# A change to a kernel

A Trainium2 kernel in raw Bass. Each change is traced through the code before it is run; then its result is given, and at the end why.

## The inputs

From the reference program:

~~~python
D_MODEL = 1024
BATCH = 1
SEQ = 256
DEPTH = 4
N_MIXERS = 3
N_A = (DEPTH + 2) // 3
N_B = (DEPTH + 1) // 3
N_C = DEPTH // 3
EPS = 1e-6
GM_CHUNK = 128
GM_GROUPS = 8
GM_INNER = 2 * D_MODEL
GM_GROUP_DIM = GM_INNER // GM_GROUPS
MLA_HEADS = 8
MLA_Q_RANK = D_MODEL // 4
MLA_KV_RANK = D_MODEL // 8
MLA_NOPE = 128
MLA_ROPE = 64
MLA_V = 128
ROPE_THETA = 10000.0
ATTN_BLOCK = 128
HG_HEADS = 8
HG_DK = 128
HG_DV = D_MODEL // HG_HEADS
HG_CHUNK = 64
FF_DIM = 2816
CONV_W = 3
DEPTH_2 = 2
D_MIX = D_MODEL
GROUP_DIM = 64
W_A = D_MIX // 4
W_SSD = D_MIX // 2
W_CONF = D_MIX - W_A - W_SSD
A_CONV = 3
SSD_HEAD_DIM = 64
SSD_HEADS = W_SSD // SSD_HEAD_DIM
SSD_GROUPS = 2
SSD_STATE = 128
SSD_CONV = 4
SSD_CHUNK = 128
SSD_XBC = W_SSD + 2 * SSD_GROUPS * SSD_STATE
CONF_KERNEL = 31
IN_COLS = 3 * W_A + W_SSD + SSD_XBC + SSD_HEADS + 2 * W_CONF
D_FF = ((8 * D_MODEL // 3 + 127) // 128) * 128
N_EXPERTS = 8
TOP_K = 2
D_FF_EXPERT = 7 * D_MODEL // 2
MOE_BLOCK = 128
EPS_2 = 1e-5
def setup_inputs(seed=0):
    out = dict(first_inputs(seed))
    for name, value in second_inputs(seed + 1).items():
        if name != "x":
            out[name + "_2"] = value
    return out
def setup_inputs(seed=0):
    import zlib
    import numpy as np
    out = dict(_drawn_inputs(seed))
    spreads = {}
    factors = {'conf_ln_g_2': 3.507,
     'conf_ln_b_2': 4.223,
     'norm_final_2': 8.125,
     'mla_q_norm_g': 3.006,
     'ssd_norm_w_2': 3.172,
     'norm_ffn_2': 2.934}
    for name, (base, spread) in spreads.items():
        noise = np.random.default_rng([zlib.crc32(name.encode()), seed]).standard_normal(out[name].shape)
        drawn = base * np.exp(spread * noise) if base else spread * noise
        out[name] = __import__('jax').numpy.asarray(drawn.astype(out[name].dtype))
    for name, factor in factors.items():
        out[name] = (out[name] * factor).astype(out[name].dtype)
    return out
~~~

## The kernel

This version passes the check below. Parts that the changes do not touch are left out, as marked.

~~~python
from contextlib import ExitStack
import concourse.bass as bass
from concourse import mybir
import numpy as np
F32 = mybir.dt.float32
I32 = mybir.dt.int32
ALU = mybir.AluOpType
ACT = mybir.ActivationFunctionType
AX_X = mybir.AxisListType.X
P = 128
TOK = 256
D = 1024
KD = D // P
# ... lines 14 to 17 left out
GM_INNER, GM_GROUPS = 2048, 8
KG = GM_INNER // P
HEADS = 8
Q_RANK, KV_RANK, NOPE, ROPE = 256, 128, 128, 64
# ... lines 22 to 24 left out
SSD_HEADS, SSD_GROUPS = 8, 2
CONF_KERNEL = 31
# ... lines 27 to 50 stand in the diff
NEG = -1e30
RING = 4
# ... lines 53 to 57 left out
FIRST_PARTS = [(0, 2), (2, 4), (4, 6), (6, 7), (7, 8)]
SLABS = {
    "gm_in": (2 * GM_INNER // 256, 16), "gm_out": (8, 16),
    "mla_a": (3, 16), "mla_qb": (2, 16), "mla_kvb": (1, 16), "mla_o": (4, 16),
    "hg_in": (16, 16), "hg_o": (4, 16), "ff_up": (KF, 16), "ff_down": (16, KF // 2),
# ... lines 63 to 72 stand in the diff
    return RANK_UNITS[r] if isinstance(r, int) and r < RANKS else LOOP_UNITS
# ... lines 74 to 77 left out
        bank, held, n = {}, {}, 0
        for step in [None] + list(expert_order()) + ["end"]:
# ... lines 80 to 98 left out
        self.slots, self.units, self.part_count, self.side = slot, made, parts, n
# ... lines 100 to 120 left out
def column_layout():
    at, n = {}, 0
# ... lines 123 to 130 left out
    ]:
        at[name] = n
        n += cols
    return at, n
# ... lines 135 to 142 stand in the diff
    def __init__(self, sem):
        self.sem = sem
        self.seen = {}
        self.made = 0
    def tick(self):
        self.made += 1
        return self.sem
    def own(self, eng):
        eng.wait_ge(self.sem, self.made)
    def wait(self, eng, n=1):
        self.seen[eng] = self.seen.get(eng, 0) + n
        eng.wait_ge(self.sem, self.seen[eng])
    def now(self, eng):
        return self.seen.get(eng, 0)
    def skip(self, eng, n):
        self.seen[eng] = self.seen.get(eng, 0) + n
def build(nc, ins, out, stages=STAGES):
    order = program_order(stages)
    first_slab, n = {}, 0
    for sec in order:
        first_slab[sec] = n
        n += SLABS[sec[0]][0]
    with ExitStack() as ctx:
        def sb(name, shape, dt=F32):
            return ctx.enter_context(nc.sbuf_tensor(name, shape, dt))
        def sem(name):
            return ctx.enter_context(nc.semaphore(name))
        ring = sb("ring", [P, RING, SLAB_TILES * P])
        X = sb("X", [P, KD, TOK])
        HT = sb("HT", [P, 2 * KD, TOK])
        H, T = HT[:, 0:KD, :], HT[:, KD:2 * KD, :]
        C = sb("C", [P, 4, 2, TOK])
        A = sb("A", [P, 32, TOK])
        B = sb("B", [P, 64, TOK])
        R = sb("R", [P, TOK])
        S = sb("S", [P, 2, TOK])
        dg = sb("dg", [P, 2, P])
        UW = sb("UW", [P, KD * (TOK + 4) + 2 * GM_GROUPS * P])
# ... lines 181 to 185 left out
        vec = sb("vec", [P, NCOL])
        con = sb("con", [P, NCONST])
# ... lines 188 to 194 left out
        passes = sb("passes", [P, 7, ENTRIES + 1])
        plan_i = sb("plan_i", [P, ENTRIES + 1], I32)
        ps = [ctx.enter_context(nc.psum_tensor(f"ps{i}", [P, 512], F32)) for i in range(8)]
# ... lines 198 to 200 left out
        ones = con[:, CONST["ones"]:CONST["ones"] + P]
        fold = con[:, CONST["fold"]:CONST["fold"] + P]
        mean = con[:, CONST["mean"]:CONST["mean"] + P]
        ones_wide = con[:, CONST["ones"]:CONST["ones"] + TOK]
        def V(name, i=0, n=1):
            return vec[:, COL[name] + i:COL[name] + i + n]
# ... lines 207 to 222 left out
        slab_done = sem("slab_done")
        pe_done = Count(sem("pe_done"))
# ... lines 225 to 227 left out
        dve_step = Count(sem("dve_step"))
        act_done = Count(sem("act_done"))
# ... lines 230 to 233 left out
        sq_ready = Count(sem("sq_ready"))
# ... lines 235 to 263 left out
        g_ready = Count(sem("g_ready"))
# ... lines 265 to 270 stand in the diff
        gate_done = sem("gate_done")
        h_made = sem("h_made")
        h_turned = sem("h_turned")
        side_done = sem("side_done")
        side_taken = sem("side_taken")
        gates_put = sem("gates_put")
        put_done = sem("put_done")
        y_done = sem("y_done")
# ... lines 279 to 332 left out
        place = B[:, 20, :].rearrange("p (t c) -> p t c", t=2)
        gplace = [B[:, 21, :].rearrange("p (t c) -> p t c", t=2), dtw[:, :].rearrange("p (t c) -> p t c", t=2)]
        gplace_t = [B[:, 22, :], R[:, :]]
        y_slot = [B[:, 24:28, :].rearrange("p a c -> p (a c)"), cact[:, :]]
# ... lines 337 to 361 stand in the diff
            if isinstance(r, int):
# ... lines 363 to 368 left out
        def slots_before(r, c):
            if isinstance(r, int):
                return counts.slot[r, c]
            return r * SLOTS + (UP_SLOTS if c == "down" else sum(n for n, _ in UP_CHUNKS[:c]))
        def side_before(r):
            return r * LOOP_SIDE + (counts.side - RANKS * LOOP_SIDE)
# ... lines 375 to 380 stand in the diff
            n = SLABS[name][0]
# ... lines 382 to 384 left out
        before, total = {}, dict(freed)
# ... lines 386 to 398 left out
        slabs_before_moe = n
        @block.sync
        def _(sp):
# ... lines 402 to 407 left out
            for k in range(KD):
                sp.dma_start(B[:, 8 * k:8 * k + 8, :].rearrange("p (q a) t -> p q (a t)", q=2), first_pairs[k])\
                  .then_inc(ada_first[k], 16)
                lo, hi = FIRST_PARTS[parts]
# ... lines 412 to 416 left out
            for name, use in order:
# ... lines 418 to 426 left out
                if g0 == 0:
                    sp.dma_start(flat_c, src[RING]).then_inc(w_ready[0], 16)
                    for b in range(1, RING):
                        sp.wait_ge(slab_done, b + 1)
                        sp.dma_start(ring[:, b, 0:tiles * P], src[RING + b]).then_inc(w_ready[b], 16)
                    sp.dma_start(wsbs[:, :], ins["spatial"][:, 0, :]).then_inc(spatial_ready, 16)
                    sp.dma_start(vec[:, VEC_FIRST:NCOL], ins["vectors"][:, VEC_FIRST:NCOL]).then_inc(vec_rest, 16)
                    s = 2 * RING
                rounds = (n - s) // RING
                if rounds > 1:
                    with sp.Fori(0, rounds) as i:
                        for b in range(RING):
                            g = g0 + s + b
                            sp.wait_ge(slab_done, i * RING + (g - RING + 1))
                            sp.dma_start(ring[:, g % RING, 0:tiles * P],
                                         src[i * RING + (use * n + s + b)]).then_inc(w_ready[g % RING], 16)
                    s += rounds * RING
                if g0 == 0:
                    sp.dma_start(con[:, CONST_FIRST:NCONST], ins["constants"][:, CONST_FIRST:NCONST]).then_inc(con_rest, 16)
                    sp.dma_start(posi[:, :], ins["positions"]).then_inc(positions_ready, 16)
                for t in range(s, n):
                    g = g0 + t
# ... lines 449 to 454 stand in the diff
                for j in range(count):
                    n = first + j
# ... lines 457 to 475 stand in the diff
                e = sp.value_load(plan_i[0:1, bass.ds(r, 1)], min_val=0, max_val=EXPERTS - 1)
                for c in (0, 1, 2, 3, "down"):
                    slots(r, c, e)
            h_ready.wait(sp, h_total - KD)
            for m in range(4):
                h_ready.wait(sp, 2)
                sp.dma_start(out[:, 2 * m:2 * m + 2, :], H[:, 2 * m:2 * m + 2, :]).then_inc(out_done, 16)
            sp.wait_ge(out_done, 64)
        @block.gpsimd
        def _(pool):
            pool.wait_ge(slab_done, RING)
# ... lines 487 to 491 left out
            for i in range(DEPTH - 1):
                pool.wait_ge(slab_done, first_slab[("ff_up", i)])
# ... lines 494 to 501 left out
        def _(pe):
# ... lines 503 to 863 left out
            def hybrid(i):
# ... lines 865 to 964 left out
                for m in range(4):
# ... lines 966 to 968 left out
                    for j in range(2):
                        bank = ps[7][:, 0:TOK] if m == 3 and j else ps[m][:, j * TOK:(j + 1) * TOK]
                        for n, k in enumerate([2, 3, 4, 5, 0, 1, 6, 7]):
                            if m == 0 and j == 0:
                                if k in (2, 0):
                                    y_made.wait(pe)
# ... lines 975 to 981 stand in the diff
            def moe(_):
# ... lines 983 to 988 left out
                last.then_inc(pe_done.sem, 1)
                banks_back("moe")
                summed(5)
                def token_rows(t):
# ... lines 993 to 1008 stand in the diff
                        pe.wait_ge(moe_ready[n % BUFFERS], 16 * (n // BUFFERS + 1))
                    else:
                        pe.wait_ge(moe_ready[n % BUFFERS], r * (16 * SLOTS // BUFFERS) + 16 * (n // BUFFERS + 1))
                def bank_back(kind, which, part):
                    pe.wait_ge(side_taken, counts.needs[kind, which, part])
                def gather(r, loop=False):
                    nu = LOOP_UNITS if loop else units_of(r)
                    pe.wait_ge(put_done, r + 1)
# ... lines 1017 to 1029 left out
                def flip(b, r=None):
# ... lines 1031 to 1039 left out
                def scatter(b, r=None):
# ... lines 1041 to 1045 left out
                    for m in range(4):
# ... lines 1047 to 1055 left out
                        last.then_inc(side_done, 1)
# ... lines 1057 to 1065 left out
                def up(r, c):
                    nu, loop = units_of(r), not isinstance(r, int)
                    hg = gathered[1] if loop else gathered[tokens_of[r]]
                    slots, width = UP_CHUNKS[c]
                    per = KD // slots
                    n = sum(k for k, _ in UP_CHUNKS[:c]) if loop else counts.slot[r, c]
                    for j in range(slots):
                        slot_ready(r, n)
                        slot = slot_of[n % BUFFERS]
# ... lines 1075 to 1080 stand in the diff
                                pe.wait_ge(h_made, made_before(r, c - 1) + (u + 1))
                            elif j == 0 and not loop and counts.bank_made[r, c][u]:
# ... lines 1083 to 1097 left out
                def down(r):
                    nu, loop = units_of(r), not isinstance(r, int)
# ... lines 1100 to 1145 left out
        def _(act):
            af = nc.scalar.activation
            ends = []
            def step(ins):
                ins.then_inc(act_step.tick(), 1)
                act_step.own(act)
# ... lines 1152 to 1337 left out
            def hgrn(_):
# ... lines 1339 to 1406 left out
                for b in range(4):
                    pe_done.wait(act)
                    ins = af(B[:, 16 + 2 * b:18 + 2 * b, :].rearrange("p a t -> p (a t)"), ps[4 + b][:, :], ACT.Ln,
                             bias=eps[:, 0:1], scale=1.0 / P)
                step(ins)
                for b in range(4):
                    af(B[:, 16 + 2 * b:18 + 2 * b, :], B[:, 16 + 2 * b:18 + 2 * b, :], ACT.Exp, scale=-0.5)\
                        .then_inc(act_done.tick(), 1)
                pair_out(15, ACT.Silu, B[:, 30:32, :].rearrange("p a t -> p (a t)"))
            def hybrid(i):
                sec, g0 = ("hy_in", i), first_slab[("hy_in", i)]
                d0 = before[sec]["dve"]
                def last_taps(t, k0):
                    act.wait_ge(slab_done, g0 + t + 1)
                    for j in range(2):
                        w = COL["conv_ssd"] + (i * 8 + k0 + j) * 5
                        ins = af(B[:, 4 + k0 + j, :], ps[t % 4][:, j * TOK:(j + 1) * TOK], ACT.Identity,
                                 bias=vec[:, w + 4:w + 5], scale=vec[:, w + 3:w + 4])
                    ins.then_inc(tap_ready.tick(), 1)
                def decays(q):
# ... lines 1427 to 1433 stand in the diff
                step(af(B[:, 20, :], B[:, 20, :], ACT.Exp))
                af(small[:, 0:1], V("a_log", i), ACT.Exp)
                af(B[:, 20, :], B[:, 20, :], ACT.Ln, bias=ones[:, 0:1]).then_inc(act_done.tick(), 1)
                last_taps(2, 4)
                pe_act.wait(act)
                af(B[:, 22:24, :].rearrange("p a t -> p (a t)"), ps[4][:, :], ACT.Copy).then_inc(act_done.tick(), 1)
                last_taps(3, 6)
                act.wait_ge(free_dve, d0 + 3)
                af(B[:, 16:20, :], B[:, 8:12, :], ACT.Silu).then_inc(act_pe.tick(), 1)
# ... lines 1443 to 1449 left out
                af(B[:, 12:16, :], B[:, 4:8, :], ACT.Silu).then_inc(act_pe.tick(), 1)
# ... lines 1451 to 1455 left out
                af(small[:, 24:28], ps[4][:, 0:4], ACT.Sqrt, bias=eps[:, 1:2], scale=D / 256)\
                    .then_inc(act_done.tick(), 1)
# ... lines 1458 to 1460 left out
                af(small[:, 28:30], ps[7][:, 0:2], ACT.Sqrt, bias=eps[:, 1:2], scale=D / W_CONF)\
# ... lines 1462 to 1475 stand in the diff
                ins.then_inc(act_pe.tick(), 1)
                dve_act.wait(act)
                af(small[:, 40:42], small[:, 38:40], ACT.Exp).then_inc(act_done.tick(), 1)
                def gates(r, c):
                    nu, width = units_of(r), UP_CHUNKS[c][1]
                    for u in range(nu):
                        if u == nu - 1:
                            act.wait_ge(moe_used, slots_before(r, c) + UP_CHUNKS[c][0])
                        else:
                            act.wait_ge(up_done, parts_before(r, c) + (u + 1))
                        af(gate_buf[u][:, 0:width // 2], ps[u][:, 0:width // 2], ACT.Silu).then_inc(gate_done, 1)
                def rows(r):
                    nu, loop = units_of(r), not isinstance(r, int)
                    bank0, at = (4, 0) if loop else (y_bank[r], batch_at(r))
                    dst = y_slot[0 if loop else flip_of[batch_of[r]]]
                    act.wait_ge(moe_used, slots_before(r, "down") + DOWN_SLOTS)
                    for g in range(4):
                        for u in range(nu):
# ... lines 1494 to 1505 stand in the diff
                    for c in range(len(UP_CHUNKS)):
# ... lines 1507 to 1512 left out
        def _(dve):
            tt, ts, stt = nc.vector.tensor_tensor, nc.vector.tensor_scalar, nc.vector.scalar_tensor_tensor
            def step(ins):
                ins.then_inc(dve_step.tick(), 1)
                dve_step.own(dve)
            def wide(ap, n):
                return ap.rearrange("p (o t) -> p o t", o=1).to_broadcast([P, n, TOK])
# ... lines 1520 to 1534 stand in the diff
            def times_gain(k, n, gain):
                for t in range(k, k + n):
                    ins = ts(X[:, t, :], X[:, t, :], vec[:, gain + t:gain + t + 1], None, ALU.mult)
# ... lines 1538 to 1553 left out
            def residual(sec, per_bank, gated, nxt, between=lambda m: None, gain=None):
                g0 = first_slab[sec]
                def add(m, k, n, bank):
                    if gated:
                        for j in range(n):
                            ins = stt(out=X[:, k + j, :], in0=bank[:, j * TOK:(j + 1) * TOK],
                                      scalar=gcol[:, k + j:k + j + 1], in1=X[:, k + j, :], op0=ALU.mult, op1=ALU.add)
                    else:
# ... lines 1562 to 1575 stand in the diff
                        gather_squares(2 * m, 2, 1)
# ... lines 1577 to 1582 left out
                    half_done.wait(dve)
# ... lines 1584 to 1591 stand in the diff
                    step(gather_squares(6, 1, 1))
# ... lines 1593 to 1595 left out
                add(3, 7, 1, ps[7]).then_inc(free_dve, 1)
# ... lines 1597 to 1604 stand in the diff
                    tt(S[:, 1, :], S[:, 1, :], T[:, 6, :], ALU.add).then_inc(sq_ready.tick(), 1)
                if ahead and nxt[0] != "moe":
                    u_tiles(nxt, 7, 1)
            def first_values(sec, shifted):
                step(nc.vector.tensor_copy(R[:, :], ps[6][:, TOK:512]))
                dve.wait_ge(slab_done, first_slab[sec] + 1)
# ... lines 1611 to 1620 left out
            def norm(kind, i):
# ... lines 1622 to 1635 left out
                for k in range(KD):
                    to = T if shift is not None else H
# ... lines 1638 to 1879 left out
            def hgrn(_):
# ... lines 1881 to 1958 left out
                def finish(b):
                    act_done.wait(dve)
# ... lines 1961 to 1973 left out
            def hybrid(i):
# ... lines 1975 to 1977 left out
                def conf_taps(n):
                    for d in range(tap[0], tap[0] + n):
# ... lines 1980 to 1989 stand in the diff
                            step(ins)
# ... lines 1991 to 2003 left out
                def differences(q):
                    pe_dve.wait(dve)
                    for h in (2 * q, 2 * q + 1):
                        b = ps[5 + 2 * (h % 2)]
                        ts(hy_l[:, h, 0:TOK], b[:, 0:TOK], hy_cols[:, 2, h:h + 1], 0.0, ALU.subtract, ALU.min)
                        ins = ts(hy_l[:, h, TOK:384], b[:, P:TOK], hy_cols[:, 3, h:h + 1], 0.0, ALU.subtract, ALU.min)
# ... lines 2010 to 2016 stand in the diff
                    diagonals(dg[:, :, :], 2, small[:, 24:26]).then_inc(diag_made.tick(), 1)
# ... lines 2018 to 2028 left out
                act_done.wait(dve)
# ... lines 2030 to 2035 left out
                act_done.wait(dve)
# ... lines 2037 to 2076 left out
                act_done.wait(dve)
                step(nc.vector.reciprocal(small[:, 24:28], small[:, 24:28]))
                diagonals(mla_dg, 4, small[:, 24:28]).then_inc(dve_pe.tick(), 1)
# ... lines 2080 to 2086 stand in the diff
                pe_dve.wait(dve)
# ... lines 2088 to 2092 left out
                act_done.wait(dve)
# ... lines 2094 to 2100 left out
                for d in range(3):
# ... lines 2102 to 2117 stand in the diff
                residual(("hy_out", i), 1, False, ("moe", 1) if i else ("swiglu", 0))
            def moe(_):
                lg, eq, one, two, l2, gt = [rt[:, n, :, :] for n in range(6)]
                m1, m2, pick = small[:, 32:34], small[:, 34:36], small[:, 36:38]
                prior = con[:, CONST["prior"]:CONST["prior"] + EXPERTS]
                prior = prior.rearrange("p (o e) -> p o e", o=1).to_broadcast([P, 2, EXPERTS])
# ... lines 2124 to 2132 left out
                pe_done.wait(dve)
                step(nc.vector.tensor_copy(lg, ps[4][:, 0:16].rearrange("p (t e) -> p t e", t=2)))
# ... lines 2135 to 2141 stand in the diff
                tt(small[:, 38:40], m2, m1, ALU.subtract)
                experts = con[:, CONST["expert"]:CONST["expert"] + EXPERTS]
# ... lines 2144 to 2149 left out
                size, rank, by_rank = temp[:, 64:72], temp[:, 72:80], temp[:, 80:88]
# ... lines 2151 to 2154 left out
                def outer(row, n=EXPERTS):
                    return row.rearrange("p (o e) -> p o e", o=1).to_broadcast([P, n, row.shape[1]])
                def inner(row, n=EXPERTS):
                    return row.rearrange("p (e o) -> p e o", o=1).to_broadcast([P, row.shape[1], n])
                def ranked(lo, hi):
                    for n in range(lo, hi):
                        ins = tt(rows[:, n, :, :], pick8, outer(facts[:, n, :]), ALU.mult)
                    step(ins)
# ... lines 2163 to 2182 stand in the diff
                                 passes[:, what + t, at], ALU.is_equal, ALU.mult)
                    return ins
                def put_tokens(r):
                    put(place, 0, units_of(r), slice(TURN[r], TURN[r] + 1)).then_inc(put_done, 1)
                def take_tokens(r, half):
                    dve.wait_ge(side_done, counts.number["gather", r, half] + 1)
                    for u in range(2 * half, min(2 * half + 2, units_of(r))):
# ... lines 2190 to 2197 stand in the diff
                step(tt(small[:, 44:46], small[:, 40:42], small[:, 42:44], ALU.mult))
                tt(one, one, each(small[:, 42:44]), ALU.mult)
# ... lines 2200 to 2211 stand in the diff
                    ins = nc.vector.tensor_copy(limit[:, c:c + 1], by_rank[:, r:r + 1])
                step(ins)
                base = con[:, CONST["base"]:CONST["base"] + nm]
# ... lines 2215 to 2231 stand in the diff
                def put_gates(b):
                    dst, at = gplace[flip_of[b]], 0
# ... lines 2234 to 2239 left out
                def mult(r, c):
                    nu, half, loop = units_of(r), UP_CHUNKS[c][1] // 2, not isinstance(r, int)
                    def turn(u):
                        dve.wait_ge(h_made, made_before(r, c) + (u + 1))
                        nc.vector.transpose(hidden_t(r, 8 * c, u, half // UNIT), hidden[u][:, 0:half]).then_inc(h_turned, 1)
# ... lines 2245 to 2255 left out
                def take_gates(b, at):
                    dve.wait_ge(side_done, at + 1)
                    nc.vector.tensor_copy(gplace_t[flip_of[b]], ps[6][:, 0:TOK]).then_inc(side_taken, 1)
                def add(at, r=None):
                    dve.wait_ge(side_taken, at)
                    for m in range(4):
                        dve.wait_ge(side_done, at + (m + 1))
                        xs = X[:, 2 * m:2 * m + 2, :].rearrange("p a t -> p (a t)")
                        tt(xs, xs, ps[7 - m % 2][:, :], ALU.add).then_inc(side_taken, 1)
                        if r is not None:
# ... lines 2266 to 2272 stand in the diff
                            for half in range((units_of(which) + 1) // 2):
                                take_tokens(which, half)
# ... lines 2275 to 2291 left out
                dve.wait_ge(plan_ready, 2)
# ... lines 2293 to 2327 left out
def lay_out(v):
# ... lines 2329 to 2377 left out
    half = ROPE // 2
# ... lines 2379 to 2407 left out
    assert [(n, COL[n]) for n in vectors] == list(COL.items())
    a["vectors"] = np.concatenate(list(vectors.values()), 1)
    s, t = np.arange(P)[:, None], np.arange(P)[None, :]
    blocks = [s == t, np.ones((P, TOK)), np.full((P, P), 1.0 / D), s <= t]
# ... lines 2412 to 2415 left out
    blocks += [np.broadcast_to(EXPERTS - np.arange(EXPERTS), (P, EXPERTS))]
    blocks += [np.broadcast_to(np.arange(EXPERTS), (P, EXPERTS))]
# ... lines 2418 to 2423 stand in the diff
    a["spatial"] = np.concatenate([ws, bs], 2).transpose(1, 0, 2)
# ... lines 2425 to 2434 left out
    ins = {k: nc.dram_tensor(k, x.shape, _mybir.dt.from_np(x.dtype), kind="ExternalInput").ap()
           for k, x in arrays.items()}
# ... lines 2437 to 2441 left out
~~~

## The check

Each version is built for the chip and then run in the instruction-level simulator with its race detector on. The run must end, and the outputs must be finite and agree with the reference within bounds. A version can fail by a data race, a semaphore race, a deadlock, NaN or inf, wrong values, a read of memory that it has not written, or a refusal by the build. The simulator fills memory that was never written with NaN and refuses most reads of bytes that still belong to an earlier tile.

## Change 1, to the kernel above

~~~diff
--- before.py
+++ after.py
@@ -27,24 +27,26 @@
 EXPERTS, EF = 8, 3584
 KE = EF // P
 UNIT = 32
-RANK_UNITS = [4, 2, 2, 3, 2, 3, 2]
-TURN = [0, 6, 5, 1, 4, 2, 3, 7]
+RANK_UNITS = [2, 3, 4, 2, 2, 3, 2]
+TURN = [0, 2, 1, 6, 4, 3, 5, 7]
 RANKS = len(RANK_UNITS)
-GROUPS = [(0, 1, 2), (3, 4), (5, 6)]
-BATCHES = [(0,), (1, 2), (3,), (5,), (4, 6)]
+GROUPS = [(0, 1), (2, 3, 4), (5, 6)]
+BATCHES = [(1,), (0, 3), (2,), (5,), (4, 6)]
 LOOP_UNITS = 2
-MORE = [(0, 128), (0, 192), (1, 96), (1, 160), (1, 224), (2, 96), (2, 160), (3, 64), (4, 64), (5, 64), (6, 64)]
+MORE = [(0, 64), (0, 128), (0, 192), (1, 128), (1, 192), (2, 96), (2, 160), (2, 224), (3, 96), (3, 160), (4, 64), (5, 64),
+        (6, 64), (7, 64)]
 ENTRIES = EXPERTS + len(MORE)
+AHEAD = 1.0e6
 UP_CHUNKS = [(4, 512), (4, 512), (4, 512), (2, 256)]
 UP_SLOTS, DOWN_SLOTS = 14, 7
 SLOTS = UP_SLOTS + DOWN_SLOTS
 SLOT = 4096
 BUFFERS = 7
 SIDE = {
-    (0, 0): [("gather", 1)], (1, 0): [("gather", 2)], (1, 1): [("flip", 0)], (2, 1): [("flip", 1)],
-    (2, 3): [("gather", 3)], (3, 0): [("gather", 4)], (3, 1): [("scatter", 0)], (4, 1): [("scatter", 1)],
-    (3, 2): [("flip", 2)], (4, 3): [("gather", 5)], (5, 0): [("gather", 6)], (5, 1): [("scatter", 2)],
-    (6, 1): [("flip", 3)], (6, "down"): [("scatter", 3), ("gather", 7), ("flip", 4)],
+    (0, 0): [("gather", 1)], (0, 1): [("gather", 2)], (1, 0): [("flip", 0)], (0, 2): [("flip", 1)],
+    (0, "down"): [("gather", 3)], (1, "down"): [("gather", 4)], (2, 0): [("scatter", 0)], (3, 0): [("flip", 2)],
+    (3, 3): [("gather", 5)], (4, 3): [("gather", 6)], (4, "down"): [("scatter", 2)], (5, 0): [("scatter", 1)],
+    (6, 0): [("flip", 3)], (5, 1): [("flip", 4)], (6, "down"): [("scatter", 3), ("gather", 7)],
 }
 LAST_BATCH = len(BATCHES) - 1
 LEVELS = [128, 64, 32, 16, 8, 4, 2, 1]
@@ -63,10 +65,14 @@
     "hy_in": (11, 16), "hy_out": (4, 16), "sw_up": (KF, 16), "sw_down": (16, KF // 2),
 }
 def expert_order():
+    yield 0, 0
     for group in GROUPS:
         for c in range(len(UP_CHUNKS)):
             for r in group:
-                yield r, c
+                if r:
+                    yield r, c
+                elif c + 1 < len(UP_CHUNKS):
+                    yield r, c + 1
         for r in group:
             yield r, "down"
 def units_of(r):
@@ -135,8 +141,9 @@
 COL, NCOL = column_layout()
 CONST = {"ident": 0, "ones": P, "mean": 3 * P, "tri": 4 * P, "mask": 5 * P, "neg": 13 * P, "sel": 14 * P,
          "iota": 22 * P, "prior": 23 * P, "expert": 23 * P + 8, "base": 23 * P + 16,
-         "nth": 23 * P + 16 + len(MORE), "fold": 23 * P + 16 + 2 * len(MORE)}
-NCONST = 24 * P + 16 + 2 * len(MORE)
+         "nth": 23 * P + 16 + len(MORE), "fold": 23 * P + 16 + 2 * len(MORE),
+         "first": 24 * P + 16 + 2 * len(MORE)}
+NCONST = 24 * P + 16 + 2 * len(MORE) + EXPERTS
 CONST_FIRST = 5 * P
 VEC_FIRST = DEPTH * 48 + DEPTH * KD
 class Count:
@@ -265,6 +272,7 @@
         act_conv = sem("act_conv")
         conv_step = sem("conv_step")
         plan_ready = sem("plan_ready")
+        u_turned = sem("u_turned")
         moe_ready = [sem(f"moe_ready{b}") for b in range(BUFFERS)]
         moe_used = sem("moe_used")
         up_done = sem("up_done")
@@ -337,25 +345,25 @@
         flat_c = C[:, :, :, :].rearrange("p a b t -> p (a b t)")
         flat_a = A[:, :, :].rearrange("p a t -> p (a t)")
         ring_flat = ring[:, :, :].rearrange("p a t -> p (a t)")
-        slot_of = [ring_flat[:, 0:SLOT], ring_flat[:, SLOT:2 * SLOT],
-                   B[:, 32:48, :].rearrange("p a t -> p (a t)"), B[:, 48:64, :].rearrange("p a t -> p (a t)"),
-                   flat_a[:, KE * P:KE * P + SLOT], HT[:, :, :].rearrange("p a t -> p (a t)"), UW[:, 0:SLOT]]
+        slot_of = [flat_a[:, KE * P:KE * P + SLOT], HT[:, :, :].rearrange("p a t -> p (a t)"),
+                   B[:, 48:64, :].rearrange("p a t -> p (a t)"), B[:, 32:48, :].rearrange("p a t -> p (a t)"),
+                   ring_flat[:, SLOT:2 * SLOT], ring_flat[:, 0:SLOT], UW[:, 0:SLOT]]
         squared = [B[:, 4 + 2 * m:6 + 2 * m, :] if m < 2 else B[:, 24 + 2 * m:26 + 2 * m, :] for m in range(4)]
         gate_buf = [flat_c[:, u * TOK:(u + 1) * TOK] for u in range(4)]
         hidden = [flat_c[:, 4 * TOK + u * TOK:4 * TOK + (u + 1) * TOK] for u in range(4)]
         counts = ExpertCounts()
         assert counts.slots == RANKS * SLOTS
         LOOP_SIDE = 6
-        tokens_of = [0, 1, 2, 0, 1, 0, 1, 1]
-        y_bank = [4, 3, 4, 4, 3, 4, 3]
-        y_bank_free = [0, 0, 1, 3, 2, 4, 5]
+        tokens_of = [2, 0, 1, 2, 0, 1, 2, 1]
+        y_bank = [3, 4, 4, 3, 4, 4, 3]
+        y_bank_free = [0, 0, 2, 1, 3, 5, 4]
         spare = [B[:, 4:8, :].rearrange("p a c -> p (a c)"), B[:, 28:32, :].rearrange("p a c -> p (a c)"),
                  con[:, CONST["mask"]:CONST["mask"] + 8 * P], con[:, CONST["sel"]:CONST["sel"] + 8 * P]]
         base_spots = [flat_a[:, u * KE * UNIT:(u + 1) * KE * UNIT] for u in range(4)]
-        spots_of = [base_spots, spare[0:2], spare[2:4], base_spots[0:3], [base_spots[3], spare[0]], base_spots[0:3],
+        spots_of = [base_spots[0:2], base_spots[2:4] + spare[0:1], base_spots, spare[0:2], spare[2:4], base_spots[0:3],
                     [base_spots[3], spare[0]]]
         batch_of = {r: b for b, rounds in enumerate(BATCHES) for r in rounds}
-        flip_of = [0, 1, 0, 0, 1]
+        flip_of = [0, 1, 0, 1, 0]
         def batch_at(r):
             return sum(RANK_UNITS[q] for q in BATCHES[batch_of[r]] if q < r)
         def made_before(r, c):
@@ -375,6 +383,7 @@
         def hidden_t(r, f, u, n=1):
             spot = (spots_of[r] if isinstance(r, int) else base_spots)[u]
             return spot[:, f * UNIT:(f + n) * UNIT]
+        squares_c = C[:, :, :, :].rearrange("p a b t -> p (a b) t")
         h_total = KD * sum(kind not in ("ada", "final_1", "moe") for kind, _ in stages)
         block = ctx.enter_context(nc.Block())
         def bank_uses(name):
@@ -449,6 +458,8 @@
                     sp.wait_ge(slab_done, g - RING + 1)
                     sp.dma_start(ring[:, g % RING, 0:tiles * P], src[use * n + t])\
                       .then_inc(w_ready[g % RING], 16)
+            last_out = first_slab[("hy_out", 1)]
+            assert last_out % RING == 2
             def slots(r, c, e):
                 at = slots_before(r, c)
                 first, count = (UP_SLOTS, DOWN_SLOTS) if c == "down" else (sum(n for n, _ in UP_CHUNKS[:c]), UP_CHUNKS[c][0])
@@ -457,19 +468,25 @@
                     b = (at + j) % BUFFERS if isinstance(r, int) else n % BUFFERS
                     if not isinstance(r, int) or at + j >= BUFFERS:
                         sp.wait_ge(moe_used, at + (j - BUFFERS + 1))
-                    elif at + j == BUFFERS - 2:
-                        sp.wait_ge(plan_ready, 2)
-                        sp.wait_ge(side_done, 1)
+                    elif at + j == 3:
+                        sp.wait_ge(slab_done, last_out + 1)
+                    elif at + j == 4:
+                        sp.wait_ge(slab_done, last_out + 2)
+                    elif at + j == 5:
+                        sp.wait_ge(slab_done, slabs_before_moe)
+                    elif at + j == 6:
+                        sp.wait_ge(u_turned, 2)
                     src = ins["w_moe_up"][e * UP_SLOTS + n] if n < UP_SLOTS else \
                         ins["w_moe_down"][e * DOWN_SLOTS + (n - UP_SLOTS)]
                     sp.dma_start(slot_of[b], src).then_inc(moe_ready[b], 16)
-            sp.wait_ge(slab_done, slabs_before_moe)
-            sp.wait_ge(plan_ready, 1)
-            for group in GROUPS:
-                chosen = {r: sp.value_load(plan_i[0:1, TURN[r]:TURN[r] + 1], min_val=0, max_val=EXPERTS - 1) for r in group}
-                for r, c in expert_order():
-                    if r in group:
-                        slots(r, c, chosen[r])
+            chosen = {0: 0}
+            for r, c in expert_order():
+                if r not in chosen:
+                    sp.wait_ge(plan_ready, 1)
+                    for q in next(group for group in GROUPS if r in group):
+                        if q:
+                            chosen[q] = sp.value_load(plan_i[0:1, TURN[q]:TURN[q] + 1], min_val=0, max_val=EXPERTS - 1)
+                slots(r, c, chosen[r])
             sp.wait_ge(plan_ready, 2)
             end = sp.value_load(plan_i[0:1, ENTRIES:ENTRIES + 1], min_val=EXPERTS, max_val=ENTRIES)
             with sp.Fori(RANKS, end) as r:
@@ -975,7 +992,7 @@
                                 elif k == 6:
                                     act_pe.wait(pe)
                             last = mm(bank, ring[:, (g0 + m) % RING, k * 256 + j * P:k * 256 + j * P + P],
-                                      B[:, 56 + k, :], start=(n == 0), stop=(n == KD - 1))
+                                      B[:, 24 + k, :], start=(n == 0), stop=(n == KD - 1))
                         if m == 3 and j == 0:
                             last.then_inc(half_done.sem, 1)
                     last.then_inc(slab_done, 1)
@@ -993,16 +1010,16 @@
                     for k in range(KD):
                         last = nc.tensor.transpose(ps[2 * t + k // 4][:, (k % 4) * P:(k % 4 + 1) * P],
                                                    U[:, k, t * P:(t + 1) * P], ident)
-                    last.then_inc(pe_done.sem, 1)
+                    last.then_inc(u_turned, 1)
                 token_rows(0)
+                token_rows(1)
                 dve_pe.wait(pe)
-                chosen = [T[:, 0, t * EXPERTS:(t + 1) * EXPERTS] for t in range(2)]
-                mm(ps[6][:, 16:24], ones, chosen[0], start=True, stop=False)
-                mm(ps[6][:, 16:24], ones, chosen[1], start=False, stop=True).then_inc(pe_done.sem, 1)
+                chosen = [flat_c[:, t * EXPERTS:(t + 1) * EXPERTS] for t in range(2)]
                 mm(ps[7][:, 0:8], tri, chosen[0], start=True, stop=True)
                 mm(ps[7][:, 8:16], ones, chosen[0], start=True, stop=False)
                 mm(ps[7][:, 8:16], tri, chosen[1], start=False, stop=True).then_inc(pe_done.sem, 1)
-                token_rows(1)
+                mm(ps[6][:, 16:24], ones, chosen[0], start=True, stop=False)
+                mm(ps[6][:, 16:24], ones, chosen[1], start=False, stop=True).then_inc(pe_done.sem, 1)
                 act_pe.wait(pe)
                 def slot_ready(r, n):
                     if isinstance(r, int):
@@ -1075,6 +1092,8 @@
                         for u in range(nu):
                             if not loop and c == 0 and j == 0 and u % 2 == 0:
                                 pe.wait_ge(side_taken, counts.number["gather", r, u // 2] + 1)
+                            if not loop and (r, c, j, u) == (2, 0, 0, 3):
+                                pe.wait_ge(y_done, 4)
                             if j == 0 and loop and c == 0 and u == 0:
                                 pe.wait_ge(h_made, made_before(r, 0))
                             elif j == 0 and loop and c:
@@ -1427,7 +1446,7 @@
                     diff_made.wait(act)
                     af(hy_l[:, 2 * q:2 * q + 2, :], hy_l[:, 2 * q:2 * q + 2, :], ACT.Exp).then_inc(act_done.tick(), 1)
                 y0_made.wait(act)
-                af(A[:, 20:22, :].rearrange("p a t -> p (a t)"), first, ACT.Sigmoid).then_inc(act_done.tick(), 1)
+                af(A[:, 0:2, :].rearrange("p a t -> p (a t)"), first, ACT.Sigmoid).then_inc(act_done.tick(), 1)
                 pe_act.wait(act)
                 af(T[:, 2, :], ps[4][:, 0:TOK], ACT.Copy).then_inc(act_pe.tick(), 1)
                 dve_act.wait(act)
@@ -1462,14 +1481,13 @@
                     .then_inc(act_done.tick(), 1)
                 dve_act.wait(act)
                 for k in range(2):
-                    ins = af(B[:, 62 + k, :], A[:, 2 + k, :], ACT.Silu, bias=V("conf_ln_b", i * 2 + k),
+                    ins = af(B[:, 30 + k, :], A[:, 2 + k, :], ACT.Silu, bias=V("conf_ln_b", i * 2 + k),
                              scale=V("conf_ln_g", i * 2 + k))
                 ins.then_inc(act_pe.tick(), 1)
             def moe(_):
                 dve_act.wait(act)
-                pe_done.skip(act, 1)
                 for t in range(2):
-                    pe_done.wait(act, 3 if t else 1)
+                    act.wait_ge(u_turned, t + 1)
                     for n in (2 * t, 2 * t + 1):
                         ins = af(B[:, 8 + 2 * n:10 + 2 * n, :].rearrange("p a t -> p (a t)"), ps[n][:, :], ACT.Identity,
                                  scale=small[:, 24 + t:25 + t])
@@ -1494,12 +1512,12 @@
                             ins = af(dst[(at + u) * UNIT:(at + u + 1) * UNIT, g * TOK:(g + 1) * TOK],
                                      ps[bank0 + u // 2][g * UNIT:(g + 1) * UNIT, (u % 2) * TOK:(u % 2 + 1) * TOK], ACT.Copy)
                         ins.then_inc(y_done, 1)
+                act.wait_ge(plan_ready, 2)
                 for r, c in expert_order():
                     if c == "down":
                         rows(r)
                     else:
                         gates(r, c)
-                act.wait_ge(plan_ready, 2)
                 end = act.value_load(plan_i[0:1, ENTRIES:ENTRIES + 1], min_val=EXPERTS, max_val=ENTRIES)
                 ends.append(end)
                 with act.Fori(RANKS, end) as r:
@@ -1520,15 +1538,15 @@
             def diagonals(dst, n, cols):
                 each = cols.rearrange("p (n o) -> p n o", o=1).to_broadcast([P, n, P])
                 return tt(dst, ident.rearrange("p (o c) -> p o c", o=1).to_broadcast([P, n, P]), each, ALU.mult)
-            def square(k, n=2):
+            def square(k, n=2, to=T):
                 xs = X[:, k:k + n, :]
-                return tt(T[:, k:k + n, :], xs, xs, ALU.mult)
-            def gather_squares(k, n, half=0):
+                return tt(to[:, k:k + n, :], xs, xs, ALU.mult)
+            def gather_squares(k, n, half=0, to=T):
                 for t in range(k, k + n):
                     if t == 0:
                         continue
-                    first = T[:, 0, :] if t == 1 else S[:, half, :]
-                    ins = tt(S[:, half, :], first, T[:, t, :], ALU.add)
+                    first = to[:, 0, :] if t == 1 else S[:, half, :]
+                    ins = tt(S[:, half, :], first, to[:, t, :], ALU.add)
                     if t < 6:
                         step(ins)
                 return ins
@@ -1562,14 +1580,15 @@
                         xs = X[:, k:k + n, :].rearrange("p a t -> p (a t)")
                         ins = tt(xs, xs, bank[:, 0:n * TOK], ALU.add)
                     return ins
+                to = squares_c if nxt[0] == "moe" else T
                 ahead = nxt[0] in ("final_1", "moe") or early(*nxt)
                 for m in range(3):
                     between(m)
                     dve.wait_ge(slab_done, g0 + per_bank * (m + 1))
                     add(m, 2 * m, 2, ps[m] if per_bank == 1 else ps[4 + m % 2]).then_inc(free_dve, 1)
                     dve.wait_ge(free_dve, before[sec]["dve"] + m + 1)
-                    step(square(2 * m))
-                    gather_squares(2 * m, 2)
+                    step(square(2 * m, to=to))
+                    gather_squares(2 * m, 2, to=to)
                     if gain is not None:
                         step(times_gain(2 * m, 2, gain))
                         step(square(2 * m))
@@ -1584,8 +1603,8 @@
                 else:
                     dve.wait_ge(slab_done, g0 + 3 * per_bank + per_bank // 2)
                 step(add(3, 6, 1, ps[3] if per_bank == 1 else ps[5]))
-                step(square(6, 1))
-                gather_squares(6, 1)
+                step(square(6, 1, to))
+                gather_squares(6, 1, to=to)
                 if gain is not None:
                     step(times_gain(6, 1, gain))
                     step(square(6, 1))
@@ -1597,8 +1616,8 @@
                 dve.wait_ge(free_dve, before[sec]["dve"] + 4)
                 if nxt[0] == "moe":
                     u_tiles(nxt, 7, 1)
-                step(square(7, 1))
-                gather_squares(7, 1).then_inc(sq_ready.tick(), 1)
+                step(square(7, 1, to))
+                gather_squares(7, 1, to=to).then_inc(sq_ready.tick(), 1)
                 if gain is not None:
                     step(times_gain(7, 1, gain))
                     step(tt(T[:, 6, :], X[:, 7, :], X[:, 7, :], ALU.mult))
@@ -1980,10 +1999,10 @@
                         for k in range(2):
                             c = COL["conf_conv"] + (i * 2 + k) * 32 + CONF_KERNEL - 1 - d
                             if d == 0:
-                                ins = ts(A[:, 2 + k, :], A[:, 18 + k, :], vec[:, c:c + 1], vec[:, c + 1:c + 2],
+                                ins = ts(A[:, 2 + k, :], A[:, 8 + k, :], vec[:, c:c + 1], vec[:, c + 1:c + 2],
                                          ALU.mult, ALU.add)
                             else:
-                                ins = stt(out=A[:, 2 + k, d:TOK], in0=A[:, 18 + k, 0:TOK - d],
+                                ins = stt(out=A[:, 2 + k, d:TOK], in0=A[:, 8 + k, 0:TOK - d],
                                           scalar=vec[:, c:c + 1], in1=A[:, 2 + k, d:TOK],
                                           op0=ALU.mult, op1=ALU.add)
                         if d < CONF_KERNEL - 1:
@@ -2010,7 +2029,7 @@
                     ins.then_inc(diff_made.tick(), 1)
                 act_done.wait(dve)
                 dve.wait_ge(slab_done, g0 + 2)
-                tt(A[:, 18:20, :].rearrange("p a t -> p (a t)"), A[:, 20:22, :].rearrange("p a t -> p (a t)"), ps[1][:, :],
+                tt(A[:, 8:10, :].rearrange("p a t -> p (a t)"), A[:, 0:2, :].rearrange("p a t -> p (a t)"), ps[1][:, :],
                    ALU.mult).then_inc(free_dve, 1)
                 dve.wait_ge(free_dve, d0 + 1)
                 if i == 0:
@@ -2080,7 +2099,7 @@
                 conf_taps(CONF_KERNEL - tap[0]).then_inc(dve_pe.tick(), 1)
                 pe_dve.wait(dve)
                 for q in range(4):
-                    ins = stt(out=B[:, 58 + q, :], in0=B[:, 44 + q, :], scalar=V("ssd_norm", i * 4 + q),
+                    ins = stt(out=B[:, 26 + q, :], in0=B[:, 44 + q, :], scalar=V("ssd_norm", i * 4 + q),
                               in1=ps[6][:, (q // 2) * TOK:(q // 2 + 1) * TOK], op0=ALU.mult, op1=ALU.mult)
                 ins.then_inc(y_made.tick(), 1)
                 dve_pe.own(dve)
@@ -2102,16 +2121,16 @@
                     for k in range(2):
                         c = COL["conv_a"] + (i * 2 + k) * 3 + 2 - d
                         if d == 0:
-                            ins = ts(A[:, 14 + k, :], A[:, 12 + k, :], vec[:, c:c + 1], None, ALU.mult)
+                            ins = ts(A[:, 6 + k, :], A[:, 12 + k, :], vec[:, c:c + 1], None, ALU.mult)
                         else:
-                            ins = stt(out=A[:, 14 + k, d:TOK], in0=A[:, 12 + k, 0:TOK - d], scalar=vec[:, c:c + 1],
-                                      in1=A[:, 14 + k, d:TOK], op0=ALU.mult, op1=ALU.add)
+                            ins = stt(out=A[:, 6 + k, d:TOK], in0=A[:, 12 + k, 0:TOK - d], scalar=vec[:, c:c + 1],
+                                      in1=A[:, 6 + k, d:TOK], op0=ALU.mult, op1=ALU.add)
                     step(ins)
                 pe_dve.wait(dve)
                 tt(A[:, 2:4, :], A[:, 2:4, :], wide(ps[5][:, TOK:512], 2), ALU.mult).then_inc(dve_act.tick(), 1)
                 dve.wait_ge(slab_done, g0 + 11)
                 for k in range(2):
-                    ins = tt(B[:, 56 + k, :], A[:, 14 + k, :], ps[2][:, k * TOK:(k + 1) * TOK], ALU.mult)
+                    ins = tt(B[:, 24 + k, :], A[:, 6 + k, :], ps[2][:, k * TOK:(k + 1) * TOK], ALU.mult)
                     if k == 0:
                         ins.then_inc(free_dve, 1)
                 ins.then_inc(y_made.tick(), 1)
@@ -2135,7 +2154,7 @@
                 best(one, lg, m1)
                 step(stt(out=l2, in0=one, scalar=NEG, in1=lg, op0=ALU.mult, op1=ALU.add))
                 best(two, l2, m2)
-                temp = T[:, :, :].rearrange("p a t -> p (a t)")
+                temp = flat_c
                 facts = temp[:, 0:56].rearrange("p (n e) -> p n e", e=EXPERTS)
                 chosen, place_no, gate = facts[:, 0:2, :], facts[:, 2:4, :], facts[:, 4:6, :]
                 tt(chosen, one, two, ALU.add).then_inc(dve_pe.tick(), 1)
@@ -2163,20 +2182,24 @@
                     for n in range(lo, hi):
                         ins = nc.vector.tensor_reduce(passes[:, n, 0:EXPERTS], rows[:, n, :, :], AX_X, ALU.add)
                     step(ins)
-                pe_done.wait(dve, 2)
+                iota = con[:, CONST["iota"]:CONST["iota"] + P]
+                pe_done.wait(dve)
+                step(ts(place_no, ps[7][:, 0:16].rearrange("p (t e) -> p t e", t=2), 1.0, None, ALU.subtract))
+                for t in range(2):
+                    ins = ts(place[:, t, 0:RANK_UNITS[0] * UNIT], iota[:, 0:RANK_UNITS[0] * UNIT], place_no[:, t, 0:1],
+                             chosen[:, t, 0:1], ALU.is_equal, ALU.mult)
+                ins.then_inc(put_done, 1)
+                pe_done.wait(dve)
                 step(nc.vector.tensor_copy(size, ps[6][:, 16:24]))
                 key = temp[:, 88:96]
-                step(stt(out=key, in0=size, scalar=float(EXPERTS), in1=con[:, CONST["prior"]:CONST["prior"] + EXPERTS],
+                step(stt(out=key, in0=size, scalar=float(EXPERTS), in1=con[:, CONST["first"]:CONST["first"] + EXPERTS],
                          op0=ALU.mult, op1=ALU.add))
                 step(tt(square8, outer(key), inner(key), ALU.is_gt))
                 step(nc.vector.tensor_reduce(rank, square8, AX_X, ALU.add))
                 step(tt(pick8, outer(rank), inner(experts), ALU.is_equal))
                 ranked(6, 7)
                 nc.vector.tensor_copy(plan_i[:, 0:EXPERTS], passes[:, 6, 0:EXPERTS]).then_inc(plan_ready, 1)
-                pe_done.wait(dve)
-                step(ts(place_no, ps[7][:, 0:16].rearrange("p (t e) -> p t e", t=2), 1.0, None, ALU.subtract))
                 ranked(0, 4)
-                iota = con[:, CONST["iota"]:CONST["iota"] + P]
                 def put(dst, what, nu, at, off=0):
                     for t in range(2):
                         ins = ts(dst[:, t, off * UNIT:(off + nu) * UNIT], iota[:, 0:nu * UNIT], passes[:, 2 + t, at],
@@ -2190,8 +2213,8 @@
                         ins = nc.vector.transpose(gathered[tokens_of[r]][:, u * TOK:(u + 1) * TOK],
                                                   ps[6 + half][:, (u % 2) * TOK:(u % 2 + 1) * TOK])
                     ins.then_inc(side_taken, 1)
-                put_tokens(0)
                 take_tokens(0, 0)
+                put_tokens(1)
                 act_done.wait(dve)
                 step(ts(small[:, 42:44], small[:, 40:42], 1.0, None, ALU.add))
                 step(nc.vector.reciprocal(small[:, 42:44], small[:, 42:44]))
@@ -2200,12 +2223,10 @@
                 step(tt(two, two, each(small[:, 44:46]), ALU.mult))
                 step(tt(gate, one, two, ALU.add))
                 step(tt(sized8, pick8, outer(size), ALU.mult))
-                take_tokens(0, 1)
-                put_tokens(1)
                 ranked(4, 6)
                 nm = len(MORE)
                 cand = temp[:, 768:768 + 7 * nm].rearrange("p (n c) -> p n c", c=nm)
-                limit, live, nth = temp[:, 864:864 + nm], temp[:, 880:880 + nm], temp[:, 896:896 + nm]
+                limit, live, nth = temp[:, 866:866 + nm], temp[:, 880:880 + nm], temp[:, 894:894 + nm]
                 step(nc.vector.tensor_reduce(by_rank, sized8, AX_X, ALU.add))
                 for c, (r, _) in enumerate(MORE):
                     nc.vector.tensor_copy(cand[:, :, c:c + 1], passes[:, :, r:r + 1])
@@ -2215,17 +2236,18 @@
                 tt(cand[:, 2:4, :], cand[:, 2:4, :], outer(base, 2), ALU.subtract)
                 step(tt(live, limit, base, ALU.is_gt))
                 step(nc.vector.tensor_tensor_scan(nth, ones[:, 0:nm], live, 0.0, ALU.mult, ALU.add))
-                hot = temp[:, 1024:1024 + nm * nm].rearrange("p (j c) -> p j c", c=nm)
+                hot = temp[:, 908:908 + nm * nm].rearrange("p (j c) -> p j c", c=nm)
                 count = con[:, CONST["nth"]:CONST["nth"] + nm]
                 step(tt(hot, outer(nth, nm), inner(count, nm), ALU.is_equal))
                 step(tt(hot, hot, outer(live, nm), ALU.mult))
-                more = temp[:, 1152:1152 + 7 * nm * nm].rearrange("p (n j c) -> p n j c", j=nm, c=nm)
-                for n in range(7):
-                    ins = tt(more[:, n, :, :], hot, outer(cand[:, n, :], nm), ALU.mult)
-                step(ins)
-                for n in range(7):
-                    ins = nc.vector.tensor_reduce(passes[:, n, EXPERTS:ENTRIES], more[:, n, :, :], AX_X, ALU.add)
-                step(ins)
+                more = temp[:, 1104:1104 + 4 * nm * nm].rearrange("p (n j c) -> p n j c", j=nm, c=nm)
+                for lo, hi in ((0, 4), (4, 7)):
+                    for n in range(lo, hi):
+                        ins = tt(more[:, n - lo, :, :], hot, outer(cand[:, n, :], nm), ALU.mult)
+                    step(ins)
+                    for n in range(lo, hi):
+                        ins = nc.vector.tensor_reduce(passes[:, n, EXPERTS:ENTRIES], more[:, n - lo, :, :], AX_X, ALU.add)
+                    step(ins)
                 nc.vector.tensor_copy(plan_i[:, EXPERTS:ENTRIES], passes[:, 6, EXPERTS:ENTRIES])
                 ts(plan_i[:, ENTRIES:ENTRIES + 1], nth[:, nm - 1:nm], float(EXPERTS), None, ALU.add)\
                     .then_inc(plan_ready, 1)
@@ -2266,7 +2288,7 @@
                             dve.wait_ge(side_taken, at + (m + 1))
                             tt(squared[m], X[:, 2 * m:2 * m + 2, :], X[:, 2 * m:2 * m + 2, :], ALU.mult)\
                                 .then_inc(last_squared, 1)
-                after_flip = {0: 2, 1: 4, 2: 3}
+                after_flip = {0: 2, 1: 3, 2: 4}
                 def side(step):
                     for kind, which in SIDE.get(step, []):
                         if kind == "gather":
@@ -2418,6 +2440,7 @@
     blocks += [np.broadcast_to(np.array([b for _, b in MORE]), (P, len(MORE)))]
     blocks += [np.broadcast_to(np.arange(1, len(MORE) + 1), (P, len(MORE)))]
     blocks += [s % UNIT == t]
+    blocks += [np.broadcast_to(EXPERTS - np.arange(EXPERTS) + AHEAD * (np.arange(EXPERTS) == 0), (P, EXPERTS))]
     a["constants"] = np.concatenate([b.astype(np.float32) for b in blocks], 1)
     ws = f["gm_w_s"].transpose(0, 3, 1, 2).reshape(2, P, GM_GROUPS * P)
     bs = np.broadcast_to(f["gm_b_s"].reshape(2, 1, GM_GROUPS * P), (2, P, GM_GROUPS * P))
~~~

### Trace

**Step 1, hunks.**
- Constants: `RANK_UNITS`, `TURN`, `GROUPS`, `BATCHES`, `MORE` (11 to 14 entries), `AHEAD`, `SIDE`.
- `expert_order` starts with (0, 0) and shifts round 0 one chunk ahead. `CONST["first"]` adds 8 columns.
- New semaphore `u_turned`. `slot_of` is permuted; `tokens_of`, `y_bank`, `y_bank_free`, `spots_of` and `flip_of` are new; `squares_c` is on C.
- SP: slots 3 to 6 get their own waits, and the opening waits on `slabs_before_moe` and `plan_ready` go. Round 0 uses expert 0 without a `value_load`.
- PE: hy_out reads B[24:32]; token rows signal `u_turned`; `chosen` is in `flat_c`; ps[7] counts precede ps[6] counts; a `y_done` 4 wait is added.
- ACT: sigmoid to A[0:2], SiLU to B[30:32], `u_turned` waits, `plan_ready` 2 before the gates.
- DVE: squares in C before moe; A 18/19 to 8/9, A 14/15 to 6/7; y at B[24:30]; planner scratch in C; first placement written directly; `more` in two passes; `after_flip`.
- Host: the `first` block is appended.

**Step 2, expert order and slots.** The order is (0,0), (0,1), (1,0), (0,2), (1,1), (0,3), (1,2), (1,3), then downs 0 and 1. Each chunk of round 0 appears once: c = 3 yields nothing for r = 0, and (0,3) came from c = 2. Slots 0 to 3 belong to (0,0) and 4 to 7 to (0,1). Slot 7 waits `moe_used` 1, so it reuses buffer 0 after its reader. `slots(0, c, 0)` indexes `ins["w_moe_up"][n]`, which is legal with integers. Round 1 is the first not in `chosen`, so `plan_ready` 1 is awaited before its `value_load`.

**Step 3, does every load find its buffer free?** The last hy_out fetch has g = last_out + 3 and waits `slab_done` g - 3 = last_out. With 4 slabs, `rounds` is 1, so the `Fori` does not run and these fetches stand in the loop `for t in range(s, n)`. Slots 0, 1 and 2 (A[14:30], HT, B[48:64]) therefore start once all hy_in slabs are consumed.
- Slot 3 is B[32:48]. DVE reads B[44:48] before `y_made`, and the first hy_out slab needs `y_made`; `slab_done` last_out + 1 closes it.
- Slot 4 is ring columns 4096:8192, ring buffers 2 and 3. With `last_out % RING == 2` these hold hy_out slabs 0 and 1; last_out + 2 is exact.
- Slot 5 is ring buffers 0 and 1, slabs 2 and 3; `slabs_before_moe` fits.
- Slot 6 is UW[0:4096]; its last printed readers are the transposes, and `u_turned` 2 counts both.

**Step 4, does anything still use slots 0 to 2 late in hybrid(1)?** The late writers were A[14:16], A[18:22] and B[56:64]. All moved: A[6:8], A[8:10], A[0:2], B[24:32]. hy_out reads `B[:, 24 + k, :]`, k = 0..7: k 0,1 from `24 + k`, 2 to 5 from `26 + q`, 6,7 from `30 + k`. All eight have writers. Residual squares left T for C, and router scratch left T too. `T[:, 2, :]` remains, written by ACT and handed on through `act_pe`; its place relative to hy_in slab 11 on PE is left out. Other uses of A[4:12] and B[48:56] in hybrid are also left out. No printed line shows an overlap.

**Step 5, C.** `square(2m, to)` and `gather_squares` share `to`; for nxt = moe it is C viewed as [P, 8, 256], and `(6, 1, to)` passes it positionally in the right place. The `gain` branches keep T for both their write and read. Scratch: cand 768 to 768 + 98 = 866, limit to 880, live to 894, nth to 908, hot 908 + 196 = 1104, more 1104 + 784 = 1888, under 2048. The second pass of `more` overwrites after the reduces' `step`. ACT's gate buffers overlap C[0:1024], while `act.wait_ge(plan_ready, 2)` now stands before them. DVE's own hidden writes come after the planner in program order, and each waits for `gate_done`, which ACT raises only after its `plan_ready` 2 wait; that wait is what orders them.

**Step 6, is the plan complete?** Key = 8·size + 8 - e, plus 1e6 for expert 0; integers near 1,002,056 are exact in fp32. The Trainium skill's VectorE page gives exactness below 2^24. Expert 0 takes rank 0.
- Rank 0 is round 0: 64 tokens, extras at 64, 128, 192 reach 256.
- Rank 1 is round 2: 128, extras 128 and 192 reach 256.
- Rank 2 is round 1: 96, extras reach 288.
- Rank 3 is round 5: 96, extras reach 224 (at most 170 needed).
- Ranks 4, 5, 6 are rounds 4, 6, 3: 64, then 128; at most 128, 102, 85 needed.
- Rank 7 is entry 7, the loop's first, plus (7, 64): 128 against 73.

The `first` offset 24P + 16 + 2·14 follows the 128 columns of `fold`, matching the block order.

**Step 7, semaphores in the planner.** PE increments `pe_done` for logits, tri counts and size counts; DVE waits once for each, in that order. The old waits of 2 included a token-row increment, now on `u_turned`. ACT drops its skip and both waits together. A later ACT use of `pe_done` would see a lower count; none is printed after moe.
`put_done` 1 comes from the direct placement: place_no stepped, iota 0..63, masked by `chosen`. PE's gather 0 waits 1. `take_tokens(0, 0)` waits for its completion before `put_tokens(1)` rewrites `place`. Two units make one half, so dropping the second half is consistent. ACT's `plan_ready` 2 needs only gather 0, the exponentials and DVE work; its own Exp is issued before that wait, so no cycle forms.

**Step 8, PSUM.** Round 0 puts y in bank 3, round 1 in 4 and 5. Round 2 needs bank 3 for unit 3; `(2, 0, 0, 3)` waits `y_done` 4, round 0's four increments. Free counts: round 2 after 2 rounds, 3 after 1, 4 after 3, 5 after 5, 6 after 4. Each names the last round that had its y in these banks.

**Step 9, tokens and hidden spots.** Buffer 2 serves 0, 3, 6; buffer 0 serves 1, 4; buffer 1 serves 2, 5, 7. Gather 3 at (0, down) follows (0,3); gather 4 follows (1,3); gather 5 at (3,3) follows (2,3); gather 6 at (4,3) follows (3,3). Buffer 1 now carries four units where it carried two; its declaration is left out. Spots: rounds 0 and 1 use base 0-1, base 2-3 and spare 0; rounds 2 to 4 reuse them only after downs 0 and 1. They are disjoint within each group.

**Step 10, flip buffers.** Batches 0, 2, 4 share y slot 0; 1, 3 share slot 1. Scatter 0 at (2,0) precedes down(2); scatter 1 at (5,0) precedes down(5). Scatter 2 stands at (4, "down"), while `rows(4)` writes slot 0 after down(4)'s `moe_used`. Is the side work before or after its step? If after, ACT could overwrite rows still being read. The driver lines are left out. Entries such as old (1,0): gather 2 and (3,0): gather 4, each one step ahead of use, suit side work placed before the step, which closes it. Flips agree: `after_flip` maps 0 to 2, 1 to 3, 2 to 4, same parity each time.

**Step 11, weighing.** No printed line yields a certain fault. The riskiest access is the early load of slots 0 to 2, resting on `sp.wait_ge(slab_done, g - RING + 1)` and the moved A, B and T buffers; scatter 2's position is next. A failure would most likely be a data race there. The forecast is a pass.

Verdict before the run: it passes the check (chance of passing: 66 in 100).

### Result

The version failed with a data race.

~~~text
PsumBankConflict: PSUM bank conflict (core 0): PE WRITE(ps6) and the earlier DVE READ(ps6) both use PSUM bank 6, partitions 0-31, and nothing orders them: the earlier instruction is DVE instruction #1784 and engine PE is only synchronized with DVE instructions through #1783.
Prior Instruction I-17738 : DVE TensorCopy wait:S[pe_done]>=44 out=[dt.float32@C_set+64:[[2048, 128], [1, 8]]] in=[dt.float32@ps6_set+16:[[512, 128], [1, 8]]]  update:S[dve_step]++1
Current Instruction I-7476 :  PE Matmult wait:S[side_taken]>=0 out=[dt.float32@ps6_set:[[512, 32], [1, 256]]] in=[dt.float32@B_set+2048:[[16384, 128], [1, 256]], dt.float32@B_set+5120:[[16384, 128], [1, 32]]] start_tensor_calc=True stop_tensor_calc=False tile_size=(128, 32) tile_position=(0, 0) 
~~~

## Trying a fix

The current instruction is a PE matmul with `place` (B offset 5120, B[:, 20]) as moving or stationary data: round 0's gather into ps6. The prior one is DVE #1784, `nc.vector.tensor_copy(size, ps[6][:, 16:24])`, waiting `pe_done` 44. The gather waits `put_done` 1, and `side_taken` only for 0. After change 1 `ins.then_inc(put_done, 1)` stands before the copy, so it vouches for DVE up to #1783 alone; PE may overwrite the expert sizes while they are read. Formerly `put_tokens(0)` came after the copy. A repair must finish the copy before `put_done` rises. Moving the copy ahead of the placement reuses existing signals. The ps7 read already stands before it, under `step`; no other printed place shows the slip.

~~~diff
--- before.py
+++ after.py
@@ -2186,10 +2186,10 @@
                 pe_done.wait(dve)
                 step(ts(place_no, ps[7][:, 0:16].rearrange("p (t e) -> p t e", t=2), 1.0, None, ALU.subtract))
+                pe_done.wait(dve)
+                step(nc.vector.tensor_copy(size, ps[6][:, 16:24]))
                 for t in range(2):
                     ins = ts(place[:, t, 0:RANK_UNITS[0] * UNIT], iota[:, 0:RANK_UNITS[0] * UNIT], place_no[:, t, 0:1],
                              chosen[:, t, 0:1], ALU.is_equal, ALU.mult)
                 ins.then_inc(put_done, 1)
-                pe_done.wait(dve)
-                step(nc.vector.tensor_copy(size, ps[6][:, 16:24]))
                 key = temp[:, 88:96]
                 step(stt(out=key, in0=size, scalar=float(EXPERTS), in1=con[:, CONST["first"]:CONST["first"] + EXPERTS],
~~~

The copy's `step` completes before the placement starts, so `put_done` 1 now covers the ps6 read. PE issues both count groups before any gather, so the earlier `pe_done` wait forms no cycle, and its counts stay in order. No memory or semaphore total changes. The remaining risk is a second fault that this early stop hid: the first slot loads, or scatter 2 beside `rows(4)`, both resting on left-out lines. A pass is more likely than not. Chance of passing: 77 in 100.

The patched version passed the check.

The run confirms that the fault is gone and that no further fault showed in the check; the patched version was not run on a chip. The patch cures the fault. It gives up one overlap: the first placement no longer runs ahead of the size counts, so `put_done` and gather 0 now wait for the copy of the sizes as well. The try's "A repair must finish the copy before `put_done` rises" is too strict: gather 0 could instead wait on a signal of the copy itself, or the counts could go to a bank that gather 0 does not write.

## Why change 1 failed

A signal covers only work that is finished when the signal rises. Whoever waits on it may reuse a bank and quadrant only if every earlier read of that bank and quadrant by another engine is covered by that signal or by another wait. Before the change, the copy of the sizes was stepped ahead of `put_tokens(0)`, so the same `put_done` that announced the placement also certified that bank 6 had been read.

The rule on the bank comes from the Trainium skill's PSUM page: a TensorE write and a VectorE read of one bank and quadrant together raise `PSUM_COLLISION`, and the colliding read mostly returns wrong data. On a chip the sizes could be read wrong, and an early gather could also replace them outright (not run).

The trace in hindsight. Step 7 went wrong. It says "`put_done` 1 comes from the direct placement" and checks that `place` is ready and not rewritten early, but not that the bank which gather 0 writes has been read. Step 7 listed the three `pe_done` waits in order but never set the third, with its copy, against the signal standing above it. Step 8 covered only the y banks.

The printed code shows the clash: `take_tokens` reads `ps[6 + half]`, so gather 0 lands in the bank that holds the sizes.

Step 11's "No printed line yields a certain fault" is therefore false: the missing order holds on every schedule, though the actual overlap depends on timing. It also ranked the early slot loads as the riskiest access, with scatter 2's position next; the check of the patched version found no fault in either. Step 10's "which closes it" was not earned: side work placed after old (1,0) or (3,0) would also come before its use, so those entries do not decide whether side work stands before or after its step.

To carry over. When a semaphore increment is moved ahead of other work on its engine, list every read and write that stood before it and now stands after it. Then check whether an engine that waits on it can clash with one of them, over the same bytes in SBUF or the same bank and quadrant in PSUM, with no other wait to order the two.
